# A change to a kernel

A Trainium2 kernel in raw Bass. Each change is traced through the code before it is run; then its result is given, and at the end why.

## The inputs

From the reference program:

~~~python
D_MODEL = 1024
BATCH = 1
SEQ = 256
DEPTH = 1
FOURIER_GROUPS = 4
FOURIER_GROUP_DIM = 128
D_FOURIER = FOURIER_GROUPS * FOURIER_GROUP_DIM
D_CONV = D_MODEL
CONV_WIDTH = 3
N_BRANCHES = 2
D_IN_PROJ = D_FOURIER + 3 * D_CONV + N_BRANCHES * D_MODEL
N_EXPERTS = 16
EC_CAPACITY = 2
D_EXPERT = 2048
N_MOD = 6
RMS_EPS = 1e-6
HEAD_DIM = 64
NSA_HEADS = 8
NSA_KV_GROUPS = 2
NSA_HPG = NSA_HEADS // NSA_KV_GROUPS
NSA_WIDTH = NSA_HEADS * HEAD_DIM
NSA_KV_WIDTH = NSA_KV_GROUPS * HEAD_DIM
CMP_LEN = 32
CMP_STRIDE = 16
CMP_HIDDEN = 2 * HEAD_DIM
SLC_BLOCK = 64
SLC_TOPN = 16
WINDOW = 512
MOBA_HEADS = 8
MOBA_WIDTH = MOBA_HEADS * HEAD_DIM
MOBA_BLOCK = 256
MOBA_TOPK = 3
TOTAL_HEADS = NSA_HEADS + MOBA_HEADS
Q_CHUNK = 32
COL_WIDTHS = (NSA_WIDTH, 6 * NSA_KV_WIDTH, 3 * NSA_HEADS, NSA_WIDTH, 3 * MOBA_WIDTH, MOBA_WIDTH, 2 * D_MODEL)
IN_COLS = NSA_WIDTH + 6 * NSA_KV_WIDTH + 3 * NSA_HEADS + NSA_WIDTH + 3 * MOBA_WIDTH + MOBA_WIDTH + 2 * D_MODEL
DEPTH_3 = 2
def setup_inputs(seed=0):
    out = dict(first_inputs(seed))
    for name, value in second_inputs(seed + 1).items():
        if name != "x":
            out[name + "_2"] = value
    for name, value in third_inputs(seed + 2).items():
        if name != "x":
            out[name + "_3"] = value
    return out
def setup_inputs(seed=0):
    import zlib
    import numpy as np
    out = dict(_drawn_inputs(seed))
    spreads = {}
    factors = {'g_norm_mix': 3.807,
     'b_gate': 8.0,
     'g_norm_moe': 5.534,
     'b_router': 8.0,
     'cmp_pe_k_2': 8.0,
     'na_rpb_3': 6.211,
     'diff_lambda_3': 6.296,
     'diff_subln_3': 2.78,
     'mla_q_norm_3': 8.0,
     'mla_kv_norm_3': 8.0}
    for name, (base, spread) in spreads.items():
        noise = np.random.default_rng([zlib.crc32(name.encode()), seed]).standard_normal(out[name].shape)
        drawn = base * np.exp(spread * noise) if base else spread * noise
        out[name] = __import__('jax').numpy.asarray(drawn.astype(out[name].dtype))
    for name, factor in factors.items():
        out[name] = (out[name] * factor).astype(out[name].dtype)
    return out
~~~

## The kernel

This version passes the check below. Parts that the changes do not touch are left out, as marked.

~~~python
import math
from contextlib import ExitStack
import numpy as np
import concourse.bass as bass
from concourse import mybir
ALU = mybir.AluOpType
ACT = mybir.ActivationFunctionType
AX_X = mybir.AxisListType.X
F32 = mybir.dt.float32
F32R = mybir.dt.float32r
P = 128
T = 256
TT = T // P
D = 1024
# ... lines 15 to 21 left out
RINGM = 6
BIG = 1e30
NHEAD = 16
HD = 64
NCMP = (T - 32) // 16 + 1
# ... lines 27 to 33 stand in the diff
NA_SPAN = T // GRID_W
REL = 2 * T
NAREL = 2 * GRID_W
def t5_bucket(rel):
    nb, exact = 16, 8
    side = np.where(rel > 0, nb, 0)
    n = np.abs(rel)
    q = np.maximum(n, 1).astype(np.float32) / np.float32(exact)
    large = exact + (np.log(q) / np.float32(math.log(1024 / exact)) * np.float32(nb - exact)).astype(np.int32)
    return side + np.where(n < exact, n, np.minimum(large, nb - 1))
def build_constants():
    c = {}
    tok = np.arange(T)
    c["ident"] = np.eye(P)
    c["ones"] = np.ones((P, P))
    q, k = tok[:, None], tok[None, :]
    causal = np.where(q >= k, (q - k).astype(np.float64), BIG)
    c["dist"] = np.concatenate([causal[:P, :P], causal[P:, :]], axis=1)
    end = np.arange(16) * 16 + 31
    dc = np.where((q >= end[None, :]) & (np.arange(16)[None, :] < NCMP), (q - end[None, :]).astype(np.float64), BIG)
    c["cmpdist"] = dc.reshape(TT, P, 16).transpose(1, 0, 2).reshape(P, 32)
    c["cmpvalid"] = (tok >= 31).astype(np.float64).reshape(TT, P).T
    col = np.arange(GRID_W)
    start = np.clip(col - NA_COLS // 2, 0, GRID_W - NA_COLS)
    out = ~((col[None, :] >= start[:, None]) & (col[None, :] < start[:, None] + NA_COLS))
    c["nawin"] = np.tile(np.where(out, BIG, 0.0), (2, NA_SPAN))
    half = 16
    freq = np.float32(10000.0) ** (-np.arange(half, dtype=np.float32) / np.float32(half))
    ang = (tok.astype(np.float32)[:, None] * freq[None, :]).astype(np.float32)
    for n, f in (("cos", np.cos), ("sin", np.sin)):
# ... lines 64 to 69 stand in the diff
    mult = sum(((np.abs(rel) <= w // 2) & (rel % d == 0)).astype(np.int64) for w, d in NDIL)
    add = np.zeros((P, REL))
    add[4:8] = np.where(mult > 0, -np.log(np.maximum(mult, 1)), BIG)
    names = list(c)
    kept = np.concatenate([c[n] for n in names], axis=1).astype(np.float32)
    at, pos = {}, 0
    for n in names:
        at[n] = (pos, c[n].shape[1])
        pos += c[n].shape[1]
    a = 2 * np.pi * (np.outer(tok, tok) % T) / T
    s = 1.0 / math.sqrt(T * P)
    dft_s = np.concatenate([np.cos(a) * s, np.sin(a) * s], axis=1).reshape(TT, P, 2 * T).transpose(1, 0, 2)
    b = 2 * np.pi * (np.outer(np.arange(P), np.arange(P)) % P) / P
    dft = np.concatenate([dft_s.reshape(P, TT * 2 * T), np.cos(b), -np.sin(b)], axis=1).astype(np.float32)
    return kept, at, dft, np.concatenate([hot, add], axis=1).astype(np.float32)
def slope(i):
    return float(np.float32(2.0 ** (-8.0 * (i + 1) / NHEAD)))
# ... lines 87 to 107 left out
AT = {n: i for i, n in enumerate(PIECES)}
# ... lines 109 to 112 left out
LAT = {n: i for i, n in enumerate(LP)}
# ... lines 114 to 137 left out
def parted(n, count):
    return [("part", n, r, count) for r in range(count)] + [("piece", n)]
def woven(pieces, count, jobs):
    out, done, total = [], 0, len(pieces) * count
    for i, n in enumerate(pieces):
        for r in range(count):
            out.append(("part", n, r, count))
            if r == count - 1:
                out.append(("piece", n))
            upto = len(jobs) * (i * count + r + 1) // total
            out += [("job", j) for j in jobs[done:upto]]
            done = upto
    return out
# ... lines 151 to 180 left out
CH2 += [("kc", U2AT["kv"], KT, 512, 0, 256, 0, "kc"), ("ksvs", U2AT["kv"], KT, 512, 256, 256, 0, "vs"),
        ("kw", U2AT["kvwg"], KT, 280, 0, P, 0, "kw"), ("vwg", U2AT["kvwg"], KT, 280, P, P + 24, 0, "vw")]
# ... lines 183 to 189 left out
CH3 += [(n, L3AT[("win1", "win3", "win4", "win5")[i // 2]], KT, 512, 256 * (i % 2), 256, 0, n)
        for i, n in enumerate(("qa0", "ka0", "va0", "qb0", "kb0", "vb0", "qc0", "kc0"))]
CH3 += [("vc0", L3AT["win2"], KT, 256, 0, 256, 0, "vc0")]
CH3 += [(f"wo3_{h}", L3AT[f"wo{h // 2}"], KT, 512, 256 * (h % 2), 256, 0, f"wo3_{h}") for h in range(4)]
CH3 += [(f"gu{i}", L3AT[f"gu{i // 2}"], KT, 512, 256 * (i % 2), 256, 0, f"gu{i}") for i in range(22)]
# ... lines 195 to 207 stand in the diff
    full = []
    for item in plan:
        full.append(item)
        if item[0] == "part" and item[1] in own[1:]:
# ... lines 212 to 219 left out
PLAN2 = with_splits(PLAN2, CH2, None)
PLAN3 = with_splits(PLAN3, CH3, 34)
WOVEN3 = PLAN3.index(("part", "qb0", 0, 8))
def program(nc, a, cst_at, out):
    with ExitStack() as ctx:
        def sb(name, cols, parts=P):
            return ctx.enter_context(nc.sbuf_tensor(name, [parts, cols], F32))[:, :]
        def sem(name):
            return ctx.enter_context(nc.semaphore(name))
        def dram(name, shape):
            return nc.dram_tensor(name, shape, F32, kind="Internal").ap()
        def twice(name, cols):
            with nc.sbuf_tensor(name, [P, cols], F32) as t:
                t = t[:, :]
            return t, ctx.enter_context(nc.sbuf_tensor(name + "_r", [P, cols], F32R))[:, :]
# ... lines 235 to 243 left out
        psum = ctx.enter_context(nc.psum_tensor("psum", [P, 8, 512], F32))[:, :, :]
        def K(name):
            o, n = cst_at[name]
            return cst[:, o:o + n]
        def R(at, kt, c=2):
            return arena_r[:, at:at + c * kt * T].rearrange("p (c k t) -> p c k t", c=c, k=kt)
        ident, ones = K("ident"), K("ones")
        class Place:
            def __init__(self, at):
                self.at = at
            def __call__(self, n):
                self.at += n
                assert self.at <= ARENA, self.at
                return arena[:, self.at - n:self.at]
# ... lines 258 to 311 left out
        top8 = pm(8)
        pp = pm((NE + 1) * 4).rearrange("p (e t c) -> p e t c", e=NE + 1, t=TT)
        cur = pm(4)
        p2 = Place(D)
        zA = p2(D).rearrange("p (t n) -> p t n", t=TT)
# ... lines 317 to 327 stand in the diff
        qbT = p2(4 * T).rearrange("p (k t) -> p k t", k=4)
        vbn = p2(TT * 512).rearrange("p (t n) -> p t n", t=TT)
        zB = p2(TT * 512).rearrange("p (t n) -> p t n", t=TT)
        oA = p2(TT * 512).rearrange("p (t n) -> p t n", t=TT)
        oB = p2(TT * 512).rearrange("p (t n) -> p t n", t=TT)
        mAT = p2(KT * T).rearrange("p (k t) -> p k t", k=KT)
        mBT = p2(KT * T).rearrange("p (k t) -> p k t", k=KT)
        xn3 = mAT.rearrange("p k t -> p (k t)").rearrange("p (t d) -> p t d", t=TT)
        mixn = mBT.rearrange("p k t -> p (k t)").rearrange("p (t d) -> p t d", t=TT)
        ksP = arena[:, 0:4 * T].rearrange("p (f g t) -> p f g t", f=2, g=2)
        kwP = p2(4 * T).rearrange("p (f g t) -> p f g t", f=2, g=2)
        kbP = p2(8 * T).rearrange("p (m f t) -> p m f t", m=4, f=2)
        kcP = p2(64).rearrange("p (f n) -> p f n", f=2)
        yjunk = arena[:, 3 * D:5 * D].rearrange("p (t d) -> p t d", t=TT)
# ... lines 342 to 347 stand in the diff
        q3 = p3(4 * T).rearrange("p (k t) -> p k t", k=4)
        kdP = p3(8 * T).rearrange("p (m f c t) -> p m f c t", m=2, f=2, c=2)
        knP = arena[:, 2 * D:3 * D].rearrange("p (m f t) -> p m f t", m=2, f=2)
        mixR = R(3 * D, KT)
        actR = R(3 * D, FT)
# ... lines 353 to 369 left out
        p3.at = act_end
        t5b = p3(8 * TT * T).rearrange("p (h t n) -> p h t n", h=8, t=TT)
        pj.at = p3.at
# ... lines 373 to 376 left out
        def small(n, _p=[0]):
            _p[0] += n
            assert _p[0] <= 512
            return stat[:, _p[0] - n:_p[0]]
        neghalf = small(2)
        mod = small(48)
        Am, Bm, Af = small(8), small(8), small(8)
        ssq, rstd = small(2), small(2)
        ssq4 = small(8)
        rsum, rrec = small(2), small(2)
        negmax = small(2)
        jmin, jsum, jrec = small(4), small(4), small(4)
        lamneg = small(LAYERS)
        lamsum = small(4)
        lamexp = small(4)
        subg = small(LAYERS * HD).rearrange("p (l n) -> p l n", l=LAYERS)
        hstat = small(16)
        hrstd = small(8)
# ... lines 395 to 400 stand in the diff
        na_rep = dram("na_rep", (LAYERS * 4 * 7, GRID_W * NAREL))
        w_ready = [sem(f"w_ready{i}") for i in range(RING)]
        wm_ready = [sem(f"wm_ready{i}") for i in range(RINGM)]
        w2_ready = [sem(f"w2_ready{i}") for i in range(RING)]
        c_high = [sem(f"c_high{i}") for i in range(3)]
# ... lines 406 to 408 left out
        g_ready = sem("g_ready")
        g_free = [sem(f"g_free{i}") for i in range(4)]
# ... lines 411 to 437 left out
        pad2_set, pad3_set = sem("pad2_set"), sem("pad3_set")
# ... lines 439 to 441 left out
        y_out = sem("y_out")
        merge_done = sem("merge_done")
        act_done = sem("act_done")
        k_s, k_min, k_exp, k_t, k_p, k_o, k_done = (sem(n) for n in ("k_s", "k_min", "k_exp", "k_t", "k_p", "k_o", "k_done"))
# ... lines 446 to 451 stand in the diff
            return ring[:, (n % m) * SLOT:(n % m + 1) * SLOT]
        def chunk(blk, c):
            _, n, kt, width, c0, cols, at, _ = (CH1, CH2, CH3)[blk][c]
            lo = (n % RING) * SLOT + at
            w, low = (t[:, lo:lo + kt * width].rearrange("p (k c) -> p k c", k=kt)[:, :, c0:c0 + cols]
# ... lines 457 to 459 left out
            return w, high, low
# ... lines 461 to 468 left out
        def piece(eng, i, l=None):
            if l is None:
                eng.wait_ge(g_ready, i + 1)
            else:
                eng.wait_ge(g3_ready, l * LPN + (i + 1))
        def bank_free(eng, i, l=None):
            if i >= 4:
                if l is None:
                    eng.wait_ge(g_free[i % 4], i // 4)
                else:
                    eng.wait_ge(g3_free[i % 4], l * BANK3[i % 4] + i // 4)
        def taken(eng, *idx, l=None):
            for i in sorted({i % 4: i for i in sorted(idx)}.values()):
                if l is None:
                    eng.wait_ge(g_free[i % 4], i // 4 + 1)
                else:
                    eng.wait_ge(g3_free[i % 4], l * BANK3[i % 4] + (i // 4 + 1))
        def G(i):
            return psum[:, i % 4, :]
# ... lines 488 to 498 left out
        class Splitter:
# ... lines 500 to 506 left out
            def half(self, c, i):
                self.split(c, i)
                self.next = c + i
        class High(Splitter):
            def split(self, c, i):
# ... lines 512 to 522 left out
                w, high, _ = chunk(blk, c)
                k = halves(blk, c)[i]
                nc.scalar.copy(high[:, k, :], w[:, k, :]).then_inc(c_high[blk], 1)
        class Low(Splitter):
            def split(self, c, i):
                blk, l = self.blk, self.l
                w, high, low = chunk(blk, c)
# ... lines 530 to 532 left out
                nc.vector.tensor_tensor(low[:, k, :], w[:, k, :], high[:, k, :].bitcast(F32),
                                        ALU.subtract).then_inc(c_low[blk], 1)
        def job3(j, l):
            kind, h, c, t = JOBS3[j]
            qs = slice(t * P, t * P + P)
            if kind == "mla":
                return dict(q=qmT[0:96, h, qs], k=kmT[0:96, h, :], widths=[P] * TT, bias=None,
                            v=[vd[:, i, h * HD:h * HD + HD] for i in range(TT)],
                            out=mix[:, t, 768 + h * HD:832 + h * HD], coef=None, first=True)
            b = ("na", "diff", "dil").index(kind)
            kp = kdP[:, h // 2, h % 2, c, :] if kind == "diff" else knP[:, h // 2, h % 2, :]
            bias = nab[:, h, t, :] if kind == "na" else t5b[:, h + 4 * (kind == "dil"), t, :]
            return dict(q=q3[:, 2 * (kind == "diff") + h // 2, qs], k=kp, widths=[P] * TT,
                        bias=bias, v=[v3[:, b, i, h * HD:h * HD + HD] for i in range(TT)],
                        out=mix[:, t, 256 * b + h * HD:256 * b + h * HD + HD],
                        coef=lamneg[:, bass.ds(l, 1)] if c else None, first=c == 0)
        def job2(j):
            br, h, t = JOBS2[j]
            g = h // 4
            qs = slice(t * P, t * P + P)
# ... lines 553 to 562 stand in the diff
                            out=out_, coef=None, first=True)
            kk, vv, i = (ksP, vs, 1) if br == "slc" else (kwP, vw, 2)
            return dict(q=qaT[:, h // 2, qs], k=kk[:, h % 2, g, 0:nk], widths=[P] * (t + 1), dist=dist,
                        slope=slope(2 * h), v=[vv[:, u, g * HD:g * HD + HD] for u in range(t + 1)],
                        out=out_, coef=gn[:, t, 8 * i + h:8 * i + h + 1], first=False)
        block = ctx.enter_context(nc.Block())
        @block.sync
        def _(sp):
            sp.dma_start(cst, a["c_kept"]).then_inc(in_cst, 16)
            def unit(n, *moves):
                if n >= RING:
                    sp.wait_ge(g_ready, LAST[n - RING] + 1)
# ... lines 575 to 583 left out
            def win(i):
# ... lines 585 to 590 left out
            for i in range(11):
                win(i)
                if i == 0:
# ... lines 594 to 600 left out
                    sp.dma_start(gbc, a["g_final"].unsqueeze(0).partition_broadcast(P).squeeze(1)).then_inc(in_moe, 16)
# ... lines 602 to 622 left out
            for i in [(N_MOE + j) % RING for j in range(RING)] + [RING]:
                prev = max(n for n in range(N_MOE) if n % RING == i) if i < RING else N_MOE - 1
                sp.wait_ge(g_ready, LAST[prev] + 1)
# ... lines 626 to 636 left out
            def unit2(name, *moves):
# ... lines 638 to 640 left out
                else:
                    sp.wait_ge(g_ready, LAST2[n - RING] + 1)
# ... lines 643 to 666 left out
            for l in range(LAYERS):
                def unit3(name, *moves):
                    n = L3AT[name]
                    if n < RING and l == 0:
                        prev = max(m for m in LAST2 if m % RING == n)
                        sp.wait_ge(g_ready, LAST2[prev] + 1)
# ... lines 673 to 715 left out
        def _(pool):
# ... lines 717 to 722 left out
            def rstd_of(k):
# ... lines 724 to 727 left out
                nc.gpsimd.tensor_scalar(rstd, ssq, 1.0 / D, EPS, ALU.mult, ALU.add).then_inc(n_ms, 1)
# ... lines 729 to 743 left out
            pool.dma_start(na_rep.rearrange("r (q n) -> r q n", q=GRID_W),
                           na_row.unsqueeze(1).broadcast_to([56, GRID_W, NAREL])).then_inc(rel_na, 16)
            pool.wait_ge(rel_st, 16)
            pool.dma_start(t5_rep[:, 0:P * REL].rearrange("r (q n) -> r q n", q=P),
                           t5_row.unsqueeze(1).broadcast_to([8, P, REL])).then_inc(rel_rep, 16)
            pool.wait_ge(rel_na, 16 * 10)
            rstd_of(1)
            pool.wait_ge(n_xn, 2)
            nc.gpsimd.memset(acc.rearrange("p t d -> p (t d)"), 0.0).then_inc(e_acc, 1)
            pool.wait_ge(e_sel, 1)
# ... lines 754 to 759 stand in the diff
            rstd_of(3)
            def bias_loads(l):
                for h in range(4):
                    for t in range(TT):
# ... lines 764 to 772 left out
            def roots(dst_, src, widths, sq, ms, need, at):
                pool.wait_ge(sq, need)
                for lo, hi, w in widths:
# ... lines 776 to 780 left out
            for l in range(LAYERS):
# ... lines 782 to 790 left out
                roots(hrstd, hstat, [(0, 8, HD)], d_sq, d_ms, l + 1, l + 1).then_inc(d_rstd, 1)
                roots(rstd, ssq, [(0, 2, D)], n3_sq, n3_ms, l * 4 + 4, l * 2 + 2).then_inc(n3_rstd, 1)
            pool.dma_start(gbc, a["final_norm_3"].unsqueeze(0).partition_broadcast(P).squeeze(1)).then_inc(in_fin, 16)
            roots(rstd, ssq, [(0, 2, D)], n3_sq, n3_ms, LAYERS * 4 + 2, LAYERS * 2 + 1).then_inc(n3_rstd, 1)
        @block.scalar
        def _(act):
# ... lines 797 to 821 left out
            def ada_part(u):
# ... lines 823 to 826 left out
                nc.scalar.copy(part[:, p % 2, :], G(i)).then_inc(g_free[i % 4], 1)
            act.wait_ge(v_cols, 1)
            act.wait_ge(consts_set, 2)
            nc.scalar.activation(csil[:, :, 0:1], vec1[:, 64:72].unsqueeze(2), ACT.Silu).then_inc(c_act, 1)
# ... lines 831 to 833 left out
            nc.scalar.activation(lamexp, lamsum, ACT.Exp).then_inc(lam_e, 1)
# ... lines 835 to 838 left out
            for i in (AT["uf0"], AT["uf1"]):
# ... lines 840 to 842 left out
                nc.scalar.copy(uf[:, :, 256 * h:256 * h + 256],
                               G(i).rearrange("p (t n) -> p t n", t=TT)).then_inc(g_free[i % 4], 1)
            for g in range(4):
                i = AT[f"dfta{g}"]
                piece(act, i)
                nc.scalar.copy(Bcs[:, g, :], G(i)).then_inc(g_free[i % 4], 1)
            for nm, dstT in (("v", vT), ("b", bT)):
                for h in range(4):
# ... lines 851 to 853 left out
                    nc.scalar.copy(dstT[:, 2 * h:2 * h + 2, :],
                                   G(i).rearrange("p (k t) -> p k t", k=2)).then_inc(g_free[i % 4], 1)
# ... lines 856 to 861 left out
            for b, (nm, dstT) in enumerate((("ga", gaT), ("gb", gbT))):
                for h in range(4):
# ... lines 864 to 870 left out
                    o.then_inc(g_free[i % 4], 1)
# ... lines 872 to 884 left out
            for h in (1, 3):
# ... lines 886 to 891 left out
                o.then_inc(g_free[i % 4], 1)
# ... lines 893 to 896 left out
            with act.Fori(0, NE) as e:
                act.wait_ge(e_gath, e + 1)
                nc.scalar.copy(xg, psum[:, 3, 0:T]).then_inc(e_xg, 1)
                act.wait_ge(e_unit, e * UPE + 4)
                nc.scalar.activation(sil, psum[:, 0, :], ACT.Silu).then_inc(e_sil, 1)
                act.wait_ge(e_hTp, e + 1)
                nc.scalar.copy(hT.rearrange("p s n -> p (s n)"), psum[:, 3, :]).then_inc(e_hT, 1)
                act.wait_ge(e_unit, e * UPE + UPE)
                nc.scalar.copy(ysb, psum[:, 2, 0:T]).then_inc(e_y, 1)
# ... lines 906 to 911 left out
            def take(name, d, func=ACT.Copy, scale=1.0, src=None, l=None):
                i = AT[name] if l is None else LAT[name]
                piece(act, i, l)
                src = G(i) if src is None else src(G(i))
                free = g_free if l is None else g3_free
                return nc.scalar.activation(d, src, func, scale=scale).then_inc(free[i % 4], 1)
            def two(g):
                return g.rearrange("p (k n) -> p k n", k=2)
            SC = HD ** -0.5
            for h in range(2):
                high.ahead(C2AT[f"qa{h}"])
                take(f"qa{h}", qaT[:, 2 * h:2 * h + 2, :], scale=-SC, src=two)
            high.ahead(C2AT["kc"])
            high.ahead(C2AT["ksvs"])
            take("vs", vs, src=lambda g: two(g[:, 0:2 * P]))
            high.ahead(C2AT["kw"])
            high.ahead(C2AT["vwg"])
            i = AT["vw"]
            piece(act, i)
            nc.scalar.copy(vw, two(G(i)[:, 0:2 * (P + 24)])[:, :, 0:P])
# ... lines 932 to 938 stand in the diff
            i = AT["kcT"]
            piece(act, i)
# ... lines 941 to 947 stand in the diff
                nk = sum(J["widths"])
                nc.scalar.activation(sbuf[:, b, 0:nk], sbuf[:, b, 0:nk], ACT.Exp, bias=jmin[:, b:b + 1], scale=-1.0,
                                     accum_out=jsum[:, b:b + 1]).then_inc(exps, 1)
            def probs_of(j, J, turned, used, probs, base=0, pbuf=pbuf):
                b = j % 2
                act.wait_ge(turned, base + (j + 1))
                if j >= 2:
                    act.wait_ge(used, base + (j - 1))
# ... lines 956 to 962 stand in the diff
                    if n >= 2:
                        probs_of(n - 2, job2(n - 2), j_t, j_o, j_p)
                    exp_of(n, job2(n), j_min, j_exp)
# ... lines 966 to 971 stand in the diff
                    take(n, zB[:, :, 256 * h:256 * h + 256], ACT.Silu, src=two)
                elif n[:2] == "qb":
                    take(n, qbT[:, 2 * h:2 * h + 2, :], scale=-SC, src=two)
                elif n[:2] == "kb":
                    i = AT[n]
                    piece(act, i)
                    for f in range(2):
                        o = nc.scalar.copy(kbP[HD * f:HD * f + HD, 2 * h:2 * h + 2, f, :], two(G(i)[HD * f:HD * f + HD, :]))
                    o.then_inc(g_free[i % 4], 1)
                elif n[:2] == "vb":
                    take(n, vbn[:, :, 256 * h:256 * h + 256], src=two)
                else:
                    take(n, (mAT if n[1] == "A" else mBT)[:, 2 * h:2 * h + 2, :], src=two)
            for j in (NJ2 - 2, NJ2 - 1):
# ... lines 986 to 1076 left out
        def _(pe):
            def mm(o, l, r, s=True, e=True):
                return nc.tensor.matmul(o, l, r, start=s, stop=e)
            def unit(n):
                pe.wait_ge(w_ready[n % RING], landed(n))
            def ready(o, l):
                return o.then_inc(g_ready if l is None else g3_ready, 1)
# ... lines 1084 to 1144 left out
            nc.tensor.transpose(psum[:, 5, 128:206], vrow[0:78, 1, :], ident[0:78, 0:78]).then_inc(v_used, 1)
            pe.wait_ge(in_rel, 48)
            mm(psum[0:8, 7, :], t5tab[0:32, :], t5hot[0:32, :]).then_inc(v_used, 1)
            pe.wait_ge(rel_src, 1)
            pe.wait_ge(c_act, 1)
            def mod_second(u):
# ... lines 1151 to 1155 left out
                else:
# ... lines 1157 to 1159 left out
                    mm(psum[:, 6 + r % 2, :], ones, part[:, ADA_AT[u] % 2, :]).then_inc(mod_mm, 1)
            def mod_first(u):
# ... lines 1162 to 1168 left out
                o.then_inc(g_ready, 1)
# ... lines 1170 to 1183 left out
            for g in range(4):
# ... lines 1185 to 1188 left out
                o.then_inc(g_ready, 1)
            for h in range(2):
# ... lines 1191 to 1197 left out
                o.then_inc(g_ready, 1)
# ... lines 1199 to 1225 left out
            o.then_inc(g_ready, 1)
# ... lines 1227 to 1231 left out
            o.then_inc(g_ready, 1)
# ... lines 1233 to 1237 left out
            o.then_inc(g_ready, 1)
# ... lines 1239 to 1243 left out
            o.then_inc(g_ready, 1)
# ... lines 1245 to 1307 left out
            for c in range(2):
                w = W(U2AT["w1"], 16, P, 2048 * c)
                for l in range(4):
                    for j in range(4):
                        o = mm(G(i)[32 * j:32 * j + 32, c * P:c * P + P], kb2[:, c, 4 * l + j, :], w[:, 4 * l + j, :],
                               l == 0, l == 3)
            o.then_inc(g_ready, 1)
            rows3(AT["za0"], 1, "za0", xs)
            i = AT["hk"]
            bank_free(pe, i)
            taken(pe, AT["hp"])
            for c in range(2):
                o = mm(G(i)[:, 32 * c:32 * c + 32], hkp[:, c * P:c * P + P], K("fold"))
            o.then_inc(g_ready, 1)
            rows3(AT["za1"], 1, "za1", xs)
            taken(pe, AT["hk"])
            i = AT["kcT"]
            bank_free(pe, i)
            w = slot(U2AT["kvwg"])[:, KT * 280:KT * 280 + 3 * HD]
# ... lines 1327 to 1335 stand in the diff
                mm(psum[:, 4 + j % 2, 0:sum(J["widths"])], J["q"], J["k"]).then_inc(s_, 1)
            def turn(j, J, x_, p_, t_, base=0, sbuf=sbuf):
                pe.wait_ge(x_, base + (j + 1))
                if j >= 1:
                    pe.wait_ge(p_, base + j)
                at = 0
                for i, w in enumerate(J["widths"]):
                    c = i * P
                    o = nc.tensor.transpose(psum[0:w, 6, c:c + P], sbuf[:, j % 4, at:at + w], ident)
                    at += w
                o.then_inc(t_, 1)
            def values(j, J, p_, d_, o_, base=0, pbuf=pbuf):
                pe.wait_ge(p_, base + (j + 1))
                if j >= 1:
                    pe.wait_ge(d_, base + j)
                n = len(J["widths"])
                for i, w in enumerate(J["widths"]):
# ... lines 1353 to 1361 stand in the diff
                    if n >= 2:
                        turn(n - 2, job2(n - 2), j_exp, j_p, j_t)
                    if n >= 3:
                        values(n - 3, job2(n - 3), j_p, j_done, j_o)
                    continue
                if kind == "part":
                    r, count = rest
                    (cols3 if n[0] in "mqk" else rows3)(AT[n], 1, n, xs, r=r, count=count)
            for j in (NJ - 2, NJ - 1):
                turn(j, job2(j), j_exp, j_p, j_t)
                values(j - 1, job2(j - 1), j_p, j_done, j_o)
            values(NJ - 1, job2(NJ - 1), j_p, j_done, j_o)
            for h in range(4):
# ... lines 1375 to 1383 left out
                o.then_inc(g_ready, 1)
            for q in range(2):
                for b, nm in ((0, "wa"), (1, "wb")):
                    for h in (2 * q, 2 * q + 1):
                        cols3(AT[f"{nm}{h}"], 1, f"{nm}{h}", (yR[:, 0], yR[:, 1]), k0=4 * b,
                              first=AT[f"yt{2 * b}"] if h == 0 else None)
            for h in range(4):
                rows3(AT[f"wo2_{h}"], 1, f"wo2_{h}", xs, counted=m_done if h == 0 else None)
            with pe.Fori(0, LAYERS) as l:
# ... lines 1393 to 1398 left out
                win = ("qa0", "ka0", "va0", "qb0", "kb0", "vb0", "qc0", "kc0", "vc0", "cq")
                done = set()
                for kind, n, *rest in PLAN3:
                    if kind == "job":
                        br = JOBS3[n][0]
# ... lines 1404 to 1417 left out
                    if n in win:
                        (rows3 if n[0] == "v" or n == "cq" else cols3)(i, 2, n, xs, l, r=r, count=count,
                                                                       first=LAT["n4_0"] if n == "cq" else None)
# ... lines 1421 to 1458 left out
                for h in range(4):
                    rows3(LAT[f"wo3_{h}"], 2, f"wo3_{h}", (mixR[:, 0], mixR[:, 1]), l,
                          first=LAT["mix0"] if h == 0 else None)
# ... lines 1462 to 1481 left out
        def _(dve):
# ... lines 1483 to 1490 left out
            def modulated(first, A, B, l=None, whole=None):
                for h in range(4):
# ... lines 1493 to 1505 left out
                    o.then_inc((g_free if l is None else g3_free)[i % 4], 1)
# ... lines 1507 to 1515 left out
            v.tensor_copy(vec2, psum[:, 5, 128:206]).then_inc(v_cols, 1)
            dve.wait_ge(v_used, 2)
            dve.wait_ge(in_rel, 48)
            v.scalar_tensor_tensor(t5vec[0:8, :], psum[0:8, 7, :], -1.0, diladd[0:8, :], ALU.mult,
                                   ALU.add).then_inc(rel_src, 1)
# ... lines 1521 to 1526 left out
            v.tensor_reduce(lamsum, lamprod.rearrange("p l c n -> p (l c) n"), AX_X, ALU.add).then_inc(lam_s, 1)
# ... lines 1528 to 1534 left out
            def gate_half(r):
                dve.wait_ge(mod_mm, ADA_AT[GATE_UNITS[r]] + 1)
                g = (gate_m, gate_f)[r // 2][:, 512 * (r % 2):512 * (r % 2) + 512]
                v.tensor_tensor(g, psum[:, 6 + r % 2, :], g, ALU.add).then_inc(mod_done, 1)
# ... lines 1539 to 1543 left out
            low = Low(dve, 0)
# ... lines 1545 to 1550 left out
            for h in range(2):
                i = AT[f"dftb{h}"]
                piece(dve, i)
                parts(pair(G(i)), (fmR[:, 0], fmR[:, 1]), slice(2 * h, 2 * h + 2)).then_inc(g_free[i % 4], 1)
# ... lines 1555 to 1560 left out
            for h in range(4):
# ... lines 1562 to 1568 left out
                v.tensor_tensor(cv[:, 2 * h:2 * h + 2, 1:T + 1], pair(G(i)), vT[:, 2 * h:2 * h + 2, :],
                                ALU.mult).then_inc(g_free[i % 4], 1)
# ... lines 1571 to 1594 left out
            for nm, gate in (("wf", gaT), ("wc", gbT)):
                for h in range(4):
# ... lines 1597 to 1602 left out
                    v.tensor_tensor(g, pair(G(i)), g, ALU.mult).then_inc(g_free[i % 4], 1)
# ... lines 1604 to 1610 left out
            for h in range(4):
# ... lines 1612 to 1616 left out
                v.tensor_tensor(mt, G(i).rearrange("p (t n) -> p t n", t=TT),
                                gate_m[:, c].unsqueeze(1).broadcast_to([P, TT, 256]), ALU.mult).then_inc(g_free[i % 4], 1)
                v.drain()
                v.tensor_tensor(x[:, :, c], x[:, :, c], mt, ALU.add).then_inc(x1_done, 1)
            dve.wait_ge(x1_sq, 4)
            v.tensor_reduce(ssq, ssq4.rearrange("p (t h) -> p t h", t=TT), AX_X, ALU.add).then_inc(x1_red, 1)
            normed(1, xn2)
            for h in (0, 2):
# ... lines 1625 to 1630 left out
                o.then_inc(g_free[i % 4], 1)
            i = AT["rt"]
            piece(dve, i)
            v.tensor_copy(lgp, G(i)[:, 0:T]).then_inc(g_free[i % 4], 1)
# ... lines 1635 to 1637 left out
            v.tensor_tensor(lg, G(i)[:, 0:TT * NE].rearrange("p (t e) -> p t e", t=TT),
                            brow.unsqueeze(1).broadcast_to([P, TT, NE]), ALU.add).then_inc(g_free[i % 4], 1)
            v.drain()
            v.tensor_reduce(negmax, lg, AX_X, ALU.max, negate=True).then_inc(r_lg, 1)
# ... lines 1642 to 1650 left out
            v.tensor_copy(work[0:NE, :], G(i)[0:NE, 0:T]).then_inc(g_free[i % 4], 1)
# ... lines 1652 to 1661 left out
            v.scalar_tensor_tensor(cnt[0:NE, :], mk[0:NE, :], -1000.0, cnt[0:NE, :], ALU.mult, ALU.add).then_inc(r_sel, 1)
# ... lines 1663 to 1666 left out
            v.tensor_copy(pp[:, 0:NE, :, 0], G(i)[:, 0:TT * NE].rearrange("p (t e) -> p e t", t=TT)).then_inc(g_free[i % 4], 1)
# ... lines 1668 to 1677 left out
            with dve.Fori(0, NE) as e:
# ... lines 1679 to 1685 left out
                v.tensor_tensor(xeT.rearrange("p (j c) n -> p j c n", j=4), xs_e, per_k[1], ALU.add).then_inc(e_xe, 1)
                dve.wait_ge(e_selTp, e + 1)
                v.tensor_copy(selT, psum[:, 2, 0:T]).then_inc(e_selT, 1)
# ... lines 1689 to 1691 left out
                v.tensor_tensor(gu, sil, psum[:, 1, :], ALU.mult).then_inc(e_gu, 1)
# ... lines 1693 to 1698 left out
            for t in range(TT):
                v.tensor_tensor(acc[:, t, :], acc[:, t, :], gate_f, ALU.mult)
                v.drain()
                v.tensor_tensor(x[:, t, :], x[:, t, :], acc[:, t, :], ALU.add).then_inc(x2_done, 1)
            low = Low(dve, 1)
# ... lines 1704 to 1714 left out
            def doubled(name, d):
# ... lines 1716 to 1720 left out
                o.then_inc(g_free[i % 4], 1)
# ... lines 1722 to 1727 left out
            o.then_inc(g_free[i % 4], 1)
            v.memset(kb2.rearrange("p c l n -> p (c l) n")[:, :, 2 * NCMP:32], 0.0)
            v.drain()
            for c in range(2):
                for g in range(2):
                    for u in range(2):
                        src = k2[:, c, g, 16 * u:16 * u + 16 * NCMP].rearrange("p (n r o) -> p r n o", r=8, o=2)[:, :, :, 0]
                        d = kb2[:, c, 8 * u:8 * u + 8, g * NCMP:g * NCMP + NCMP]
                        pe_ = vec2[:, 46 + 16 * c + 8 * u:54 + 16 * c + 8 * u].unsqueeze(2).broadcast_to([P, 8, NCMP])
                        o = v.tensor_tensor(d, src, pe_, ALU.add)
            o.then_inc(kb_done, 1)
            dve.wait_ge(pad2_set, 4)
            doubled("ks", ksP)
            low.ahead(C2AT["ksvs"])
            doubled("kw", kwP)
            low.ahead(C2AT["kw"])
            low.ahead(C2AT["vwg"])
            i = AT["hp"]
            piece(dve, i)
            v.tensor_copy(hkp, G(i)[:, 0:2 * P]).then_inc(g_free[i % 4], 1)
            low.ahead(C2AT["za0"])
            low.ahead(C2AT["za1"])
# ... lines 1750 to 1756 stand in the diff
                scored = psum[:, 4 + j % 2, 0:nk]
                dve.wait_ge(s_, base + (j + 1))
                if j >= 4:
                    dve.wait_ge(t_, base + (j - 3))
                if "dist" in J:
                    v.scalar_tensor_tensor(sbuf[:, b, 0:nk], J["dist"], J["slope"], scored, ALU.mult, ALU.add)
                    v.drain()
                    v.tensor_reduce(jmin[:, b:b + 1], sbuf[:, b, 0:nk], AX_X, ALU.min).then_inc(m_, 1)
                elif J["bias"] is None:
                    v.tensor_copy(sbuf[:, b, 0:nk], scored)
                    v.tensor_reduce(jmin[:, b:b + 1], scored, AX_X, ALU.min).then_inc(m_, 1)
                else:
                    v.memset(spare[:, j:j + 1], 0.0)
                    v.tensor_tensor_reduce(sbuf[:, b, 0:nk], scored, J["bias"], 1.0, 3e38,
                                           ALU.add, ALU.min, jmin[:, b:b + 1]).then_inc(m_, 1)
            def finish(j, J, x_, o_, d_, base=0):
                b = j % 4
                dve.wait_ge(x_, base + (j + 1))
                v.reciprocal(jrec[:, b:b + 1], jsum[:, b:b + 1])
                v.drain()
                if J["coef"] is not None:
                    v.tensor_tensor(jrec[:, b:b + 1], jrec[:, b:b + 1], J["coef"], ALU.mult)
                    v.drain()
                dve.wait_ge(o_, base + (j + 1))
                if J["first"]:
                    v.tensor_scalar(J["out"], psum[:, 7, 0:HD], jrec[:, b:b + 1], None, ALU.mult).then_inc(d_, 1)
                else:
# ... lines 1784 to 1790 stand in the diff
                        finish(n - 3, job2(n - 3), j_exp, j_o, j_done)
                    if n == len(NSA_JOBS) + 4:
                        v.drain()
                        taken(dve, AT["za0"], AT["za1"])
# ... lines 1795 to 1800 stand in the diff
                low.half(*behind.pop(0))
            for j in range(NJ2 - 3, NJ2):
                finish(j, job2(j), j_exp, j_o, j_done)
            v.drain()
            taken(dve, AT["zb0"], AT["zb1"])
            v.tensor_tensor(oB, oB, zB, ALU.mult).then_inc(y_done, 1)
            for h in range(4):
                i = AT[f"yt{h}"]
                piece(dve, i)
                parts(pair(G(i)), (yR[:, 0], yR[:, 1]), slice(2 * h, 2 * h + 2)).then_inc(g_free[i % 4], 1)
            low.ahead(C2AT["mB3"])
            for q in range(2):
                for nm, gate in (("wa", mAT), ("wb", mBT)):
                    for h in (2 * q, 2 * q + 1):
# ... lines 1815 to 1819 left out
                        v.tensor_tensor(g, pair(G(i)), g, ALU.mult).then_inc(g_free[i % 4], 1)
# ... lines 1821 to 1834 left out
            v.tensor_tensor(x, x, mixn, ALU.add).then_inc(x4_done, 1)
# ... lines 1836 to 1842 left out
            def head_squares():
# ... lines 1844 to 1846 left out
                v.tensor_reduce(hstat[:, 0:8], hsq.rearrange("p t h n -> p (t h) n"), AX_X, ALU.add).then_inc(d_sq, 1)
# ... lines 1848 to 1856 left out
            with dve.Fori(0, LAYERS) as l:
# ... lines 1858 to 1869 left out
                low = Low(dve, 2, l)
# ... lines 1871 to 1874 left out
                behind = []
                for at, (kind, n, *_) in enumerate(PLAN3):
# ... lines 1877 to 1915 left out
                    elif n == "uq1":
# ... lines 1917 to 1924 left out
                        v.tensor_tensor(x2, rp[:, 2, :, :, :], rp[:, 3, :, :, :], ALU.add).then_inc(rope_q, 1)
                    elif n == "ukv1":
# ... lines 1927 to 1931 left out
                        wide = [rk[:, c, :, :].unsqueeze(2).broadcast_to([P, TT, 4, 16]) for c in range(4)]
                        v.tensor_tensor(kcat[:, :, :, 64:80], wide[0], wide[1], ALU.subtract)
                        v.tensor_tensor(kcat[:, :, :, 80:96], wide[2], wide[3], ALU.add).then_inc(rope_k, 1)
# ... lines 1935 to 1943 left out
                for h in range(4):
# ... lines 1945 to 1947 left out
                    v.tensor_tensor(x[:, :, c], G(i).rearrange("p (t n) -> p t n", t=TT), x[:, :, c],
                                    ALU.add).then_inc(g3_free[i % 4], 1)
# ... lines 1950 to 1966 left out
                for q in range(4):
# ... lines 1968 to 1970 left out
                    v.tensor_tensor(xs, G(i), xs, ALU.add).then_inc(g3_free[i % 4], 1)
# ... lines 1972 to 1989 left out
    arrays.update(c_kept=kept, c_dft=dft, c_rel=rel)
# ... lines 1991 to 1996 left out
~~~

## The check

Each version is built for the chip and then run in the instruction-level simulator with its race detector on. The run must end, and the outputs must be finite and agree with the reference within bounds. A version can fail by a data race, a semaphore race, a deadlock, NaN or inf, wrong values, a read of memory that it has not written, or a refusal by the build. The simulator fills memory that was never written with NaN and refuses most reads of bytes that still belong to an earlier tile. The race detector takes semaphore waits and drains, with what follows from them, as order. Queue order serves between TensorE's matmuls and transposes, except in the row-tile case below; on another engine it does not order a compute instruction's write after an earlier compute instruction's read, whatever the distance. It also counts as data races, when nothing orders them, two engines on one PSUM bank and 32-partition quadrant, reads included; two matmuls from different row tiles of one tiling mode into one bank and quadrant; and two Pool instructions in which different Q7 cores both read or both write the same 16 partitions, the cores being counted from each operand's start partition. A wait on an engine's compute instruction covers its earlier compute instructions. Most reads of SBUF or PSUM bytes last written under another tensor's name are refused, padding included.

## Change 1, to the kernel above

~~~diff
--- before.py
+++ after.py
@@ -27,7 +27,7 @@
 DFF = ((8 * D + 3 * 256 - 1) // (3 * 256)) * 256
 FT = DFF // P
 LAYERS = 2
-ARENA = 21624
+ARENA = 21616
 GATE_UNITS = (4, 5, 10, 11)
 NDIL = ((128, 1), (512, 4), (2048, 16))
 GRID_W, NA_ROWS, NA_COLS = 64, 8, 16
@@ -64,6 +64,7 @@
         c[n] = f(ang.astype(np.float64)).reshape(TT, P, half).transpose(1, 0, 2).reshape(P, TT * half)
     c["slots"] = np.tile(np.arange(CAP) - 999.0, (P, 4))
     c["fold"] = (np.arange(P)[:, None] % 32 == np.arange(32)[None, :]).astype(np.float64)
+    c["pick"] = (np.arange(P)[:, None] // 16 == np.arange(8)[None, :]).astype(np.float64)
     rel = np.arange(REL) - (T - 1)
     hot = np.zeros((P, REL))
     hot[t5_bucket(rel), np.arange(REL)] = 1.0
@@ -195,13 +196,14 @@
 CH3 += [(f"dn{i}", L3AT[f"dn{i // 2}"], 2, D, 0, D, 2 * D * (i % 2), f"dn{i}") for i in range(11)]
 assert len(CH3) % 2 == 0
 C1AT, C2AT, C3AT = ({c[0]: i for i, c in enumerate(ch)} for ch in (CH1, CH2, CH3))
-NSA_JOBS = [(br, h, t) for h in range(8) for br in ("cmp", "slc", "win") for t in range(TT)]
+NSA_JOBS = [(br, h, t) for h in range(8) for br in ("slc", "win") for t in range(TT)]
 MOBA_JOBS = [("moba", h, t) for h in range(8) for t in range(TT)]
 JOBS2 = NSA_JOBS + MOBA_JOBS
 _tail = (names("qb", 2) + names("kb", 2) + names("vb", 2) + names("zb", 2) + names("mA", 4)
          + names("mB", 4))
 NJ2 = len(JOBS2)
-PLAN2 = woven(_tail, 4, range(NJ2))
+PLAN2 = ([("wide", "scores", t) for t in range(TT)] + parted("qb0", 4) + [("wide", "turn", t) for t in range(TT)]
+         + parted("qb1", 4) + [("wide", "values", t) for t in range(TT)] + woven(_tail[2:], 4, range(NJ2)))
 def with_splits(plan, chunks, after):
     last = {c[7]: i for i, c in enumerate(chunks)}
     own = [item[1] for item in plan if item[0] == "piece" and item[1] in last]
@@ -317,11 +319,16 @@
         p2.at = 3 * D
         qaT = p2(4 * T).rearrange("p (k t) -> p k t", k=4)
         yR = R(3 * D, KT)
+        wide = Place(p2.at)
         k2 = p2(2 * 2 * T).rearrange("p (c g t) -> p c g t", c=2, g=2)
+        vwide = wide(8 * HD).rearrange("p (h n) -> p h n", h=8)
+        swide = wide(TT * 8 * 16).rearrange("p (t h n) -> p t h n", t=TT, h=8)
+        pwide = wide(TT * P).rearrange("p (t n) -> p t n", t=TT)
+        assert wide.at <= p2.at
         kb2 = p2(2 * 16 * 32).rearrange("p (c l n) -> p c l n", c=2, l=16)
         hkp = mt2[:, 0:2 * P]
         hk = p2(64).rearrange("p (c n) -> p c n", c=2)
-        vcn = p2(2 * HD).rearrange("p (g n) -> p g n", g=2)
+        hkw = p2(2 * HD).rearrange("p (h n) -> p h n", h=8)
         vs = p2(TT * P).rearrange("p (t n) -> p t n", t=TT)
         vw = p2(TT * P).rearrange("p (t n) -> p t n", t=TT)
         gn = p2(TT * 24).rearrange("p (t n) -> p t n", t=TT)
@@ -342,6 +349,7 @@
         pj = Place(p2.at)
         sbuf = pj(4 * T).rearrange("p (b n) -> p b n", b=4)
         pbuf = pj(2 * T).rearrange("p (b n) -> p b n", b=2)
+        bwide = pj(TT * 8 * 16).rearrange("p (t h n) -> p t h n", t=TT, h=8)
         p3 = Place(0)
         nab = p3(8 * T).rearrange("p (h t n) -> p h t n", h=4, t=TT)
         p3.at = 3 * D
@@ -395,6 +403,7 @@
         halfs = small(8)
         subl = small(HD)
         spare = small(NJ3)
+        wmin, wrec = (small(TT * 8).rearrange("p (t h) -> p t h", t=TT) for _ in range(2))
         t5_row = dram("t5_row", (8, REL))
         t5_rep = dram("t5_rep", (8, (P + 1) * REL))
         na_row = dram("na_row", (LAYERS * 4 * 7, NAREL))
@@ -446,6 +455,8 @@
         in_post = sem("in_post")
         kb_done, gn_done, m_done, y_done, x4_done = (sem(n) for n in ("kb_done", "gn_done", "m_done", "y_done", "x4_done"))
         j_s, j_min, j_exp, j_t, j_p, j_o, j_done = (sem(n) for n in ("j_s", "j_min", "j_exp", "j_t", "j_p", "j_o", "j_done"))
+        q_bias, q_s, q_min, q_exp, q_norm, q_t, q_p, q_o, q_done = (
+            sem(n) for n in ("q_bias", "q_s", "q_min", "q_exp", "q_norm", "q_t", "q_p", "q_o", "q_done"))
         s_out = sem("s_out")
         rel_src = sem("rel_src")
         def slot(n, m=RING):
@@ -553,10 +564,6 @@
             out_ = (oB if br == "moba" else oA)[:, t, h * HD:h * HD + HD]
             dist = K("dist")[:, 0:P] if t == 0 else K("dist")[:, P:P + T]
             nk = P * (t + 1)
-            if br == "cmp":
-                return dict(q=qaT[:, h // 2, qs], k=kcP[:, h % 2, g * NCMP:(g + 1) * NCMP], widths=[NCMP],
-                            dist=K("cmpdist")[:, 16 * t:16 * t + NCMP], slope=slope(2 * h),
-                            v=[vcn[0:NCMP, g, :]], out=out_, coef=gn[:, t, h:h + 1], first=True)
             if br == "moba":
                 return dict(q=qbT[:, h // 2, qs], k=kbP[:, h // 2, h % 2, 0:nk], widths=[P] * (t + 1), dist=dist,
                             slope=slope(2 * h + 1), v=[vbn[:, i, h * HD:h * HD + HD] for i in range(t + 1)],
@@ -754,6 +761,12 @@
             for pad in (arena[:, 0:4 * T], kwP.rearrange("p f g t -> p (f g t)"), kbP.rearrange("p m f t -> p (m f t)"),
                         kcP.rearrange("p f n -> p (f n)")):
                 nc.gpsimd.memset(pad, 0.0).then_inc(pad2_set, 1)
+            nc.gpsimd.memset(hkw.rearrange("p h n -> p (h n)"), 0.0).then_inc(pad2_set, 1)
+            for t in range(TT):
+                for h in range(8):
+                    o = nc.gpsimd.tensor_scalar(bwide[:, t, h, 0:NCMP], K("cmpdist")[:, 16 * t:16 * t + NCMP],
+                                                slope(2 * h), None, ALU.mult)
+            o.then_inc(q_bias, 1)
             rstd_of(2)
             pool.wait_ge(x3_done, TT)
             pool.dma_start(gbc, a["norm_post_2"].partition_broadcast(P).squeeze(1)).then_inc(in_post, 16)
@@ -932,7 +945,15 @@
             take("vw", gn, ACT.Sigmoid, src=lambda g: two(g[:, 0:2 * (P + 24)])[:, :, P:P + 24])
             high.ahead(C2AT["za0"])
             take("za0", zA[:, :, 0:256], ACT.Silu, src=two)
-            take("hk", hk[:, :, 0:2 * NCMP], ACT.Silu, src=lambda g: two(g[:, 0:64])[:, :, 0:2 * NCMP])
+            act.wait_ge(pad2_set, 5)
+            i = AT["hk"]
+            piece(act, i)
+            nc.scalar.activation(hk[:, 0, 0:2 * NCMP], G(i)[:, 0:2 * NCMP], ACT.Silu)
+            for g in range(2):
+                o = nc.scalar.activation(hkw[:, 4 * g:4 * g + 4, 0:NCMP],
+                                         G(i)[:, 32 + g * NCMP:32 + (g + 1) * NCMP].unsqueeze(1).broadcast_to([P, 4, NCMP]),
+                                         ACT.Silu)
+            o.then_inc(g_free[i % 4], 1)
             high.ahead(C2AT["za1"])
             take("za1", zA[:, :, 256:512], ACT.Silu, src=two)
             act.wait_ge(pad2_set, 4)
@@ -941,7 +962,6 @@
             for f in range(2):
                 o = nc.scalar.copy(kcP[HD * f:HD * f + HD, f, 0:2 * NCMP], G(i)[HD * f:HD * f + HD, 0:2 * NCMP])
             o.then_inc(g_free[i % 4], 1)
-            take("vcn", vcn[0:NCMP, :, :], src=lambda g: two(g[0:NCMP, 0:2 * HD]))
             def exp_of(j, J, mins, exps, base=0, sbuf=sbuf):
                 b = j % 4
                 act.wait_ge(mins, base + (j + 1))
@@ -956,7 +976,7 @@
                 w = J["widths"]
                 d = pbuf[0:w[0], b, 0:len(w) * P]
                 nc.scalar.copy(d, psum[0:w[0], 6, 0:len(w) * P]).then_inc(probs, 1)
-            for kind, n, *_ in PLAN2:
+            for kind, n, *rest in PLAN2:
                 if kind == "part":
                     continue
                 if kind == "job":
@@ -966,6 +986,16 @@
                     continue
                 if kind == "split":
                     high.half(*n)
+                    continue
+                if kind == "wide":
+                    t = rest[0]
+                    if n == "scores":
+                        act.wait_ge(q_min, t + 1)
+                        nc.scalar.activation(swide[:, t, :, 0:NCMP], swide[:, t, :, 0:NCMP], ACT.Exp,
+                                             scale=-1.0).then_inc(q_exp, 1)
+                    elif n == "turn":
+                        act.wait_ge(q_t, t + 1)
+                        nc.scalar.copy(pwide[:, t, :], psum[:, 6 + t, 0:P]).then_inc(q_p, 1)
                     continue
                 h = int(n[-1])
                 if n[:2] == "zb":
@@ -1327,9 +1357,7 @@
             mm(G(i)[:, 0:2 * NCMP], w[:, 0:P], hk[:, 0, 0:2 * NCMP]).then_inc(g_ready, 1)
             i = AT["vcn"]
             bank_free(pe, i)
-            for g in range(2):
-                o = mm(G(i)[0:NCMP, g * HD:g * HD + HD], hk[:, 1, g * NCMP:g * NCMP + NCMP], w[:, P:P + HD])
-            o.then_inc(g_ready, 1)
+            mm(G(i)[:, 0:HD], hkw.rearrange("p h n -> p (h n)"), w[:, P:P + HD]).then_inc(g_ready, 1)
             def scores(j, J, s_, m_, base=0):
                 if j >= 2:
                     pe.wait_ge(m_, base + (j - 1))
@@ -1353,9 +1381,29 @@
                     o = mm(psum[:, 7, 0:HD], pbuf[0:w, j % 2, i * P:i * P + P], J["v"][i], i == 0, i == n - 1)
                 o.then_inc(o_, 1)
             NJ = len(JOBS2)
-            taken(pe, *[AT[n] for n in ("qa0", "qa1", "ks", "kw", "vs", "vw", "kcT", "vcn")])
+            taken(pe, *[AT[n] for n in ("qa0", "qa1", "kcT")])
             for kind, n, *rest in PLAN2:
+                if kind == "wide":
+                    t = rest[0]
+                    if n == "scores":
+                        for m in range(4):
+                            s_ = psum[:, 4 + t, 32 * m:32 * m + 32].rearrange("p (f n) -> p f n", f=2)[:, :, 0:NCMP]
+                            g = m // 2
+                            o = mm(s_, qaT[:, m, t * P:t * P + P], kcP[:, :, g * NCMP:(g + 1) * NCMP])
+                        o.then_inc(q_s, 1)
+                    elif n == "turn":
+                        pe.wait_ge(q_norm, t + 1)
+                        nc.tensor.transpose(psum[:, 6 + t, 0:P], swide[:, t, :, :].rearrange("p h n -> p (h n)"),
+                                            ident).then_inc(q_t, 1)
+                    else:
+                        pe.wait_ge(q_p, TT)
+                        taken(pe, AT["vcn"])
+                        mm(psum[:, 7 - t, :], pwide[:, t, :], vwide.rearrange("p h n -> p (h n)")).then_inc(q_o, 1)
+                    continue
                 if kind == "job":
+                    if n == 0:
+                        taken(pe, *[AT[m] for m in ("ks", "kw", "vs", "vw")])
+                        pe.wait_ge(q_done, TT)
                     if n == len(NSA_JOBS):
                         taken(pe, *[AT[m] for m in ("qb0", "qb1", "kb0", "kb1", "vb0", "vb1")])
                     scores(n, job2(n), j_s, j_min)
@@ -1750,7 +1798,34 @@
             taken(dve, AT["vw"])
             for t in range(TT):
                 o = v.tensor_scalar(gn[:, t, 0:8], gn[:, t, 0:8], K("cmpvalid")[:, t:t + 1], None, ALU.mult)
+            v.memset(swide.rearrange("p t h n -> p (t h) n")[:, :, NCMP:16], 0.0)
+            dve.wait_ge(q_bias, 1)
+            i = AT["vcn"]
+            piece(dve, i)
+            v.tensor_tensor(vwide, G(i)[:, 0:HD].unsqueeze(1).broadcast_to([P, 8, HD]),
+                            K("pick").unsqueeze(2).broadcast_to([P, 8, HD]), ALU.mult).then_inc(g_free[i % 4], 1)
             v.drain()
+            def per_head(ap, t):
+                return ap[:, t, :].unsqueeze(2).broadcast_to([P, 8, NCMP])
+            def wide_least(t):
+                d = swide[:, t, :, 0:NCMP]
+                dve.wait_ge(q_s, t + 1)
+                s_ = psum[:, 4 + t, 0:P].rearrange("p (h n) -> p h n", h=8)[:, :, 0:NCMP]
+                v.tensor_tensor(d, s_, bwide[:, t, :, 0:NCMP], ALU.add)
+                v.drain()
+                v.tensor_reduce(wmin[:, t, :], d, AX_X, ALU.min)
+                v.drain()
+                v.tensor_tensor(d, d, per_head(wmin, t), ALU.subtract).then_inc(q_min, 1)
+            def wide_norm(t):
+                d = swide[:, t, :, 0:NCMP]
+                dve.wait_ge(q_exp, t + 1)
+                v.tensor_reduce(wrec[:, t, :], d, AX_X, ALU.add)
+                v.drain()
+                v.reciprocal(wrec[:, t, :], wrec[:, t, :])
+                v.drain()
+                v.tensor_tensor(wrec[:, t, :], wrec[:, t, :], gn[:, t, 0:8], ALU.mult)
+                v.drain()
+                v.tensor_tensor(d, d, per_head(wrec, t), ALU.mult).then_inc(q_norm, 1)
             def least(j, J, s_, t_, m_, base=0, sbuf=sbuf):
                 b = j % 4
                 nk = sum(J["widths"])
@@ -1784,7 +1859,7 @@
                     v.scalar_tensor_tensor(J["out"], psum[:, 7, 0:HD], jrec[:, b:b + 1], J["out"],
                                            ALU.mult, ALU.add).then_inc(d_, 1)
             behind = []
-            for kind, n, *_ in PLAN2:
+            for kind, n, *rest in PLAN2:
                 if kind == "job":
                     least(n, job2(n), j_s, j_t, j_min)
                     if n >= 3:
@@ -1795,6 +1870,16 @@
                         v.tensor_tensor(oA, oA, zA, ALU.mult).then_inc(y_done, 1)
                     if behind:
                         low.half(*behind.pop(0))
+                elif kind == "wide":
+                    if n == "scores":
+                        wide_least(rest[0])
+                    elif n == "turn":
+                        wide_norm(rest[0])
+                    else:
+                        while behind:
+                            low.half(*behind.pop(0))
+                        dve.wait_ge(q_o, rest[0] + 1)
+                        v.tensor_copy(oA[:, rest[0], :], psum[:, 7 - rest[0], :]).then_inc(q_done, 1)
                 elif kind == "split":
                     behind.append(n)
             while behind:
~~~

### Trace

**Step 1. Hunks in order.**
- `ARENA` 21624 → 21616.
- Constant `pick`, [128, 8].
- `cmp` jobs leave `NSA_JOBS` (48 → 32, `NJ2` = 48). `PLAN2` gains `wide` scores, turn and values around `qb0`, `qb1`.
- `vwide`, `swide`, `pwide` are placed over `k2`. `hkw` replaces `vcn`.
- `bwide` is placed after `pbuf`.
- `wmin`, `wrec` in `stat`.
- Nine `q_*` semaphores.
- The `cmp` branch of `job2` is removed.
- Pool: `hkw` memset (`pad2_set`), 16 `tensor_scalar` into `bwide` (`q_bias`).
- ACT: `hk` split into three Silu; `take("vcn")` removed; loop names; Exp on `swide` and copy from banks 6, 7.
- PE: one `vcn` matmul; shorter `taken`; wide matmuls and transposes on banks 4 to 7; waits at job 0.
- DVE: `swide` pad memset, `vwide`, `wide_least`, `wide_norm`, loop names, copy into `oA`.

**Step 2. Space.** `k2` is 1024 columns. 512 + 256 + 256 = 1024, so the assert holds with equality. `hkw` is 128 columns like `vcn`. `pj` grows by 256: summing the printed `p2` sizes gives 3072 + 1024 + 1024 + 1024 + 64 + 128 + 256 + 256 + 48 + 1024×5 + 4096 + 1024 + 2048 + 64 = 19248. Adding 1024 + 512 + 256 gives 21040 ≤ 21616. `ARENA` drops 8 columns and `cst` gains 8; whether `arena_r` shrinks as well does not raise the total. Whether `p3` fits 21616 rests on lines left out. The printed `stat` entries reach about 315 plus `NJ3` plus 32, against 512.

**Step 3. `bwide` on Pool.** Are the bytes 20784 to 21040 free? The memset of `kcP`, which ends at 19248, already follows `pool.wait_ge(e_sel, 1)`. Whether phase-1 buffers reach 20784 is in lines left out. The 16 writes are disjoint. All 16 read `cst` from partition 0 and write from partition 0, so core k takes partitions 16k to 16k+15 each time and no two cores share a group. The `hkw` memset, at 6208 to 6336, comes right after the loop over the other pads. `q_bias` on the last instruction covers the earlier ones, and DVE waits `q_bias` ≥ 1 before `wide_least`. Later reuse by block-3 buffers follows ACT's waits on `q_min`, whose increments cover DVE's reads of `bwide`.

**Step 4. `hkw`.** The Pool memset is the fifth increment of `pad2_set`. ACT waits ≥ 5 before the Silu writes. DVE's `dve.wait_ge(pad2_set, 4)` is still met by the fourth increment of one engine. ACT's second `act.wait_ge(pad2_set, 4)` comes after the wait for 5, when the value has already passed 4; it adds nothing and cannot be met by a different event in a harmful way. PE reads `hkw` after `taken(pe, AT["hk"])`, whose increment is on the last Silu. Column 15 of each head is zero from the memset, so rows 16h+15 of `vcn` are 0.

**Step 5. Aliases over `k2`.** The last readers of `k2` are DVE's `kb2` adds, ending in `kb_done`. DVE later does `piece(dve, AT["hp"])`, and `hp` consumes `kb2`; the wait on `kb_done` is in lines left out, and it is required for PE to read `kb2` at all. That chain orders the `swide` memset and the `vwide` write after the `k2` reads. ACT's `pwide` write follows `q_t` ← `q_norm` ← DVE. All three views are in `arena`, one name.

**Step 6. Who frees `vcn`?** ACT did; DVE now increments `g_free[i % 4]` once, so the count is unchanged. Could increments on that semaphore arrive out of order? Each piece on the bank waits `bank_free` for its predecessor. Deadlock: DVE needs `vcn`, which needs `hk` (ACT after Pool) and `za1` (DVE's `low.ahead(C2AT["za1"])` comes earlier). ACT takes `kcT` without DVE. No cycle forms here.

**Step 7. Scores, t = 0, 1.** Bank 4+t, m = 0..3, columns 32m + 16f + 0..14, head 2m+f at 16h. `g = m // 2` equals h // 4. `kcP[:, f]` holds zeros in the other half, which selects the head. All four matmuls have start set. The Trainium skill, "PSUM — Partial Sum Buffer", says `first_mm` clears bits and not data, so the earlier columns survive. DVE reads only 0:15 of each head, all written, after `q_s` ≥ t+1. DVE on bank 4 runs beside PE on bank 5. Earlier users of banks 4 and 5 are those that job 0 followed in the old code. The shorter `taken` still includes `qa0`, `qa1` and `kcT`, which are ACT pieces; the last earlier use of banks 4 to 7 lies in lines left out, and job 0's scores stood near this point, after the first part of `qb0`.

**Step 8. Softmax.** `wide_least` drains between add, reduce and subtract. ACT waits `q_min`. For tokens below 31 the bias is slope×1e30 everywhere, the difference is 0, exp is 1, the sum is 15, and `cmpvalid` zeroes the gate: finite. `wide_norm` waits `q_exp` and drains three times. The `gn` scaling is drained before it. The pad memset touches column 15 only and is followed by `v.drain()`.

**Step 9. Turn and values.** Transposes go to banks 6 and 7 after `q_norm` = 1, 2. ACT copies after `q_t` = 1, 2. Values: t = 0 writes bank 7, t = 1 writes bank 6, both after `q_p` ≥ 2, so both ACT reads are done. N = 512 fp32 fills one bank. The product sums rows 16h+n of `pwide` against `vwide`, which `pick` confines to columns of head h. DVE copies bank 7−t into `oA[:, t]` after `q_o`; tile t matches.

**Step 10. Hand-over to jobs.** Job 0 waits `q_done` ≥ 2, which covers DVE's reads of banks 4 to 7; ACT's are covered by `q_p`. `ks`, `kw`, `vs`, `vw` are taken there. `slc` jobs have `first=False` and read `oA` in `finish(0)` after `j_exp` ← `j_min` ← `j_s` ← `q_done`, plus drains. `yR` over `k2` is written by DVE after `yt` pieces, which follow the values matmuls in PE's queue and complete behind their semaphore.

**Step 11. Splits and deadlock.** With no jobs between them, DVE runs no `low.half` during `qb0` and `qb1`. Those two chunks must already be split; the `own[1:]` logic and the look-ahead depth are left out. `za0`/`za1` are split ahead by the printed lines, and the split of `qb0` is not printed. If the parts of `qb0` emit splits needed by `qb1`, PE would reach `qb1` after turn, while DVE flushes `behind` only at values, which precedes `dve.wait_ge(q_o…)` and follows `wide_norm(1)`. DVE reaches that flush without PE passing `qb1`, so `qb1` is served. ACT's `high.half` items come after the turn copies or before them without needing values. No cycle. `n == len(NSA_JOBS) + 4` = 36 follows `finish(33)`, past the last NSA job 31.

**Step 12. Weighing.** No printed line shows a fault. The riskiest new accesses are the values matmul into bank 7−t, closed by `pe.wait_ge(q_p, TT)`, and the overlay on `k2`, closed through `piece(dve, AT["hp"])`. The remaining risk lies in unseen lines: `p3` against the smaller `ARENA`, the semaphore count and the split plan. The forecast is a pass.

Verdict before the run: it passes the check (chance of passing: 66 in 100).

### Result

The version passed the check. It also gave the right result on a Trainium2 chip.

## Why change 1 passed

A near version failed with a data race:

~~~text
PsumBankConflict: PSUM bank conflict (core 0): Activation READ(psum) and the earlier PE WRITE(psum) both use PSUM bank 6, partitions 0-31, and nothing orders them: the earlier instruction is PE instruction #4659 and engine Activation is only synchronized with PE instructions through #4658.
Prior Instruction I-4718 :  PE Matmult wait:S[q_norm]>=2 out=[dt.float32@psum_set+3200:[[4096, 128], [1, 128]]] in=[dt.float32@cst_set:[[1162, 128], [1, 128]], dt.float32@arena_set+4736:[[21616, 128], [1, 128]]] start_tensor_calc=True stop_tensor_calc=True is_transpose=True tile_size=(128, 128) tile_position=(0, 0)  update:S[q_t]++1
[cut]
~~~

From that version to this one:

~~~diff
--- before.py
+++ after.py
@@ -996,5 +996,5 @@
                     elif n == "turn":
                         act.wait_ge(q_t, t + 1)
-                        nc.scalar.copy(pwide[:, t, :], psum[:, 6, t * P:t * P + P]).then_inc(q_p, 1)
+                        nc.scalar.copy(pwide[:, t, :], psum[:, 6 + t, 0:P]).then_inc(q_p, 1)
                     continue
                 h = int(n[-1])
@@ -1394,5 +1394,5 @@
                     elif n == "turn":
                         pe.wait_ge(q_norm, t + 1)
-                        nc.tensor.transpose(psum[:, 6, t * P:t * P + P], swide[:, t, :, :].rearrange("p h n -> p (h n)"),
+                        nc.tensor.transpose(psum[:, 6 + t, 0:P], swide[:, t, :, :].rearrange("p h n -> p (h n)"),
                                             ident).then_inc(q_t, 1)
                     else:
~~~

The exposed place is the `turn` stage. PE issues both transposes gated only by `pe.wait_ge(q_norm, t + 1)`. ACT copies tile t after `act.wait_ge(q_t, t + 1)`, so its copy of tile 0 is unordered against PE's transpose of tile 1. `psum[:, 6 + t, 0:P]`, in the transpose and in the copy, keeps this safe: ACT reads bank 6 while PE writes bank 7.

The near version put both tiles in bank 6 at `t * P`. Its message shows I-4718 waiting `q_norm>=2`, writing `psum_set+3200` (6×512 + 128) and reading `arena_set+4736` (`swide` at 4608, plus 128), which is the t = 1 transpose. The ACT read is cut from the message. It is the t = 0 copy: ACT is synchronized only through #4658, the PE instruction just before that transpose, whereas the t = 1 copy waits `q_t` ≥ 2 and so follows #4659.

The deciding rule is in the message and in the Trainium skill, "PSUM — Partial Sum Buffer": two engines on one bank and quadrant collide even at disjoint columns. The near version on a chip: not run.

The jobs' `turn` also packs its transposes into bank 6. There `o.then_inc(t_, 1)` sits on the last transpose, and `pe.wait_ge(p_, base + j)` holds the next job's transposes until ACT's copy has finished.

The trace in hindsight. Step 9 decided it. It placed the transposes in banks 6 and 7 and closed the values matmuls with `pe.wait_ge(q_p, TT)`. It did not note that ACT's tile-0 copy overlaps the tile-1 transpose and is safe through the bank split, and step 12 did not rank that pair.

Step 2 is false in "printed `stat` entries reach about 315": they sum to 338. Step 3 calls 20784 to 21040 bytes; they are fp32 columns of `arena`. Step 6 is false in "ACT takes `kcT` without DVE": PE reaches `kcT` only after `taken(pe, AT["hp"])`, and DVE frees `hp`. DVE does so before it waits for `vcn`, so no cycle forms.

Steps 2, 3, 5, 7 and 11 rested on left-out lines: `p3`, phase-1 buffers, the `kb_done` wait, earlier users of banks 4 to 7, and the split plan. The pass settles these doubts and the semaphore count.

To carry over. When a change lets ACT or DVE read tile t from PSUM on a per-tile count while PE may already write tile t+1, check that the two tiles lie in different banks (or quadrants), or that PE waits for the read. Disjoint columns of one bank do not separate them.
